# A change to a kernel

A Trainium2 kernel in raw Bass. Each change is traced through the code before it is run; then its result is given, and at the end why.

## The inputs

From the reference program:

~~~python
D_MODEL = 1024
BATCH = 1
SEQ = 1024
DEPTH = 1
DEC_BATCH = 8
DEC_SEQ = 4
PAST_LEN = 8192
PAGE_SIZE = 128
HEAD_DIM = 64
D_A = D_MODEL // 2
N_HEADS_A = D_A // HEAD_DIM
DILATED_PATTERNS = ((128, 1), (512, 4), (2048, 16))
MAX_WINDOW = max(w for w, _ in DILATED_PATTERNS)
BAND_BLOCK = 128
POOL_WINDOWS = (2, 4, 8, 16)
N_POOL_GROUPS = len(POOL_WINDOWS)
D_B = D_MODEL // 4
POOL_GROUP_DIM = D_B // N_POOL_GROUPS
POOL_BUF = max(POOL_WINDOWS) - 1
D_C = D_MODEL // 4
N_HEADS_C = D_C // HEAD_DIM
N_MEM = 256
D_MIX = D_A + D_B + D_C
D_IN = 3 * D_A + D_B + D_C
SPLITS = (D_A, 2 * D_A, 3 * D_A, 3 * D_A + D_B)
N_EXPERT_GROUPS = 4
EXPERTS_PER_GROUP = 8
TOP_K_INNER = 2
D_EXPERT = D_MODEL // 4
DN_ALPHA = (2.0 * DEPTH) ** 0.25
DN_BETA = (8.0 * DEPTH) ** -0.25
LN_EPS = 1e-5
ATTN_SCALE = HEAD_DIM ** -0.5
kernel_name = "hymba_dilated_pool_hmoe_step"
~~~

The reference program's inputs, by name, type and shape:

~~~text
x_prompt: float32 [1, 1024, 1024]
x_sample: float32 [8, 4, 1024]
cache_win_k: float32 [1, 8, 2048, 8, 64]
cache_win_v: float32 [1, 8, 2048, 8, 64]
state_pool: float32 [1, 8, 15, 256]
cache_mem_k: float32 [1, 8, 256, 4, 64]
cache_mem_v: float32 [1, 8, 256, 4, 64]
mem_prompt: float32 [1, 256, 1024]
w_in: float32 [1, 1024, 2048]
w_mem_kv: float32 [1, 1024, 512]
w_pool: float32 [1, 4, 64, 64]
pool_scale: float32 [1, 256]
w_o: float32 [1, 1024, 1024]
ln1_g: float32 [1, 1024]
ln1_b: float32 [1, 1024]
ln2_g: float32 [1, 1024]
ln2_b: float32 [1, 1024]
w_r1: float32 [1, 1024, 4]
b_r1: float32 [1, 4]
w_r2: float32 [1, 4, 1024, 8]
b_r2: float32 [1, 4, 8]
w_gate: float32 [1, 4, 8, 1024, 256]
w_up: float32 [1, 4, 8, 1024, 256]
w_down: float32 [1, 4, 8, 256, 1024]
~~~

## The kernel

This version passes the check below. Parts that the changes do not touch are left out, as marked.

~~~python
from contextlib import ExitStack
import concourse.bass as bass
import numpy as np
from concourse import mybir
F32 = mybir.dt.float32
F32R = mybir.dt.float32r
U32 = mybir.dt.uint32
ALU = mybir.AluOpType
ACT = mybir.ActivationFunctionType
AX = mybir.AxisListType
P = 128
D = 1024
KT = D // P
# ... lines 14 to 17 left out
CH = SEQ // P + 1
# ... lines 19 to 21 left out
N_MEM = 256
# ... lines 23 to 49 left out
def shape_constants():
# ... lines 51 to 72 left out
    small = np.concatenate([np.eye(P), tri, np.ones((P, P)), iota, inv.reshape(P, 34),
# ... lines 74 to 76 left out
    return {"c_table": table.astype(f), "c_sample": sample.astype(f), "c_small": small.astype(f)}
class Steps:
    def __init__(self, eng, sem):
        self.eng, self.sem, self.n = eng, sem, 0
# ... lines 81 to 84 left out
def build(nc, I, O):
    ctx = ExitStack()
    with ctx:
        def sem(name):
            return ctx.enter_context(nc.semaphore(name))
        def overlay(name, off, a, b):
            with ExitStack() as place:
                if off:
                    place.enter_context(nc.sbuf_tensor(name + "_before", [P, off], F32))
# ... lines 94 to 107 left out
        PS = ctx.enter_context(nc.psum_tensor("psum", [P, 8 * 512], F32))
        CS = ctx.enter_context(nc.sbuf_tensor("consts", [P, 4 * P + 34 + 2 * CH], F32))
        ST = ctx.enter_context(nc.sbuf_tensor("stats", [P, 420], F32))
        h1_d = nc.dram_tensor("h1_d", [TOK, D], F32, kind="Internal").ap()
        pair_d = nc.dram_tensor("pair_d", [NPAIR, D], F32, kind="Internal").ap()
        def at(off, *dims):
# ... lines 114 to 117 left out
            elif len(dims) == 3:
                v = v.rearrange("p (a b c) -> p a b c", a=dims[0], b=dims[1])
            elif len(dims) == 4:
                v = v.rearrange("p (a b c d) -> p a b c d", a=dims[0], b=dims[1], c=dims[2])
            return v
        def bank(n):
            return PS[:, 512 * n:512 * n + 512]
        ident, tri, ones, iota = (CS[:, P * n:P * n + P] for n in range(4))
        pool_inv = CS[:, 4 * P:4 * P + 34].rearrange("p (a b) -> p a b", a=2)
        tok1 = CS[:, 4 * P + 34:4 * P + 34 + CH]
        valid = CS[:, 4 * P + 34 + CH:4 * P + 34 + 2 * CH]
        QT, KTT, QC, UH = at(0, 4, TOK), at(4224, 4, TOK), at(8448, 2, TOK), 16
        V = at(10560, CH, D_A)
        KM, VM = at(15168, 2, N_MEM), at(15680, 2, D_C)
# ... lines 132 to 138 left out
        MT = at(39568, KT, N_MEM)
# ... lines 140 to 146 left out
        PMS, PTM = at(49296, N_MEM), at(49552, 2, P)
# ... lines 148 to 169 left out
        MN, DEN, RD = ST[:, 0:96], ST[:, 96:192], ST[:, 192:288]
# ... lines 171 to 186 left out
        s_xk = [sem(f"s_xk{k}") for k in range(KT)]
        s_w = [sem(f"s_w{g}") for g in range(5)]
        s_mem, s_state = sem("s_mem"), sem("s_state")
        s_proj, s_hi, s_lo = sem("s_proj"), sem("s_hi"), sem("s_lo")
        s_pe_d, s_pe_a = sem("s_pe_d"), sem("s_pe_a")
        s_copy = [sem(f"s_copy{i}") for i in range(2)]
        s_store = sem("s_store")
        s_pool = sem("s_pool")
        s_tb = [sem(f"s_tb{i}") for i in range(2)]
        s_ring = [sem(f"s_ring{i}") for i in range(2)]
        s_S, s_min, s_exp = sem("s_S"), sem("s_min"), sem("s_exp")
# ... lines 198 to 204 stand in the diff
        s_std, s_h1 = sem("s_std"), sem("s_h1")
        s_ht, s_hte, s_rt = sem("s_ht"), sem("s_hte"), sem("s_rt")
        s_h1d = sem("s_h1d")
        s_M, s_rank, s_oh, s_ohx, s_idx = sem("s_M"), sem("s_rank"), sem("s_oh"), sem("s_ohx"), sem("s_idx")
        s_rx, s_ra = sem("s_rx"), sem("s_ra")
        s_pair, s_flag, s_gv, s_gs = (sem(n) for n in ("s_pair", "s_flag", "s_gv", "s_gs"))
        s_gf = [[sem(f"s_gf{i}_{h}") for h in range(2)] for i in range(4)]
        s_wd = [sem(f"s_wd{i}") for i in range(5)]
        s_gx = [sem(f"s_gx{i}") for i in range(5)]
        s_past = sem("s_past")
# ... lines 215 to 231 left out
        def row_sum(c):
# ... lines 233 to 235 left out
            return PS[:, 1024 * (j % 4):1024 * (j % 4) + 1024]
# ... lines 237 to 249 left out
        def parts(high, low, *ix):
            return tuple(t[(slice(None),) + ix] for t in (high, low))
# ... lines 252 to 269 left out
        for m in range(2):
            proj.append((KM[:, m, :], lambda k, m=m: WF[0][:, k, m * P:m * P + P], lambda k: MT[:, k, :], W_G["m"], 1.0, P, N_MEM))
        for m in range(2):
            proj.append((VM[:, m, :], lambda k, m=m: MT[:, k, m * P:m * P + P], lambda k: WF[0][:, k, 256:512], W_G["m"], 1.0, P, N_MEM))
        NPROJ = len(proj)
        last_of = {g: max(n for n, t in enumerate(proj) if t[3] == g) for g in range(5)}
        def proj_out(n, copy):
            d, _, _, _, _, m, w = proj[n]
            src = bank(n % 8)[0:m, 0:w]
            if isinstance(d, tuple):
                copy(d[0], src[:, 0:w - SMP])
                return copy(d[1], src[:, w - SMP:w].rearrange("p (b t) -> p b t", t=DT))
            return copy(d, src)
# ... lines 283 to 286 left out
        splits = []
        for k in range(KT):
            splits += [(s_xk[k], 32, XF[:, k, :], XH[:, k, :], XL[:, k, :]),
                       (s_xk[k], 32, WF[0][:, k, :], WH[0][:, k, :], WL[0][:, k, :])]
        for g in (1, 2, 3):
            sl = W_SLOT[g]
            splits += [(s_w[g], 16) + tuple(t[sl][:, k:k + 2, :] for t in (WF, WH, WL)) for k in range(0, KT, 2)]
        splits_of = {0: range(0, 2 * KT), 1: range(2 * KT, 2 * KT + 4), 2: range(2 * KT + 4, 2 * KT + 8), 3: range(2 * KT + 8, 2 * KT + 12)}
        def rounded_part(act, j):
            load, count, full, high, _ = splits[j]
            act.wait_ge(load, count)
            nc.scalar.copy(high, full).then_inc(s_hi, 1)
        def rest(dve, j):
            _, _, full, high, low = splits[j]
            dve.wait_ge(s_hi, j + 1)
            nc.vector.tensor_tensor(low, full, high.bitcast(F32), ALU.subtract).then_inc(s_lo, 1)
        def splits_after(n):
            for g in (2, 3):
                q = n // 2 - (last_of[g - 2] // 2 + 1)
                if 0 <= q < 4:
                    return [splits_of[g][q]]
            return []
        def wo_parts(k):
            return WO[:, k, :], WOH[:, k, :], WOL[:, k, :]
        def cat_parts(c):
# ... lines 312 to 320 stand in the diff
            nb = i + 1 if kind == "w" else 2
            unit_items.append(list(range(len(items), len(items) + (nb + 1) // 2)))
            items += [(u, list(range(b0, min(b0 + 2, nb))), nb) for b0 in range(0, nb, 2)]
        NI = len(items)
        on_act = [units[u][0] == "w" or n % 2 == 1 for n, (u, _, _) in enumerate(items)]
        copied = [sum(on_act[m] == on_act[n] for m in range(n + 1)) for n in range(NI)]
        def item_done(eng, n):
            if on_act[n]:
                eng.wait_ge(s_Ta, copied[n])
            else:
                eng.wait_ge(s_Td, copied[n])
        extra = {u: [] for u in range(-1, NU)}
# ... lines 333 to 342 left out
        xlist = [e for u in range(-1, NU) for e in extra[u]]
        xnum = {e: n for n, e in enumerate(xlist)}
        xbank = {e: 6 + (u + 1) % 2 for u in range(-1, NU) for e in extra[u]}
        x_before = [sum(len(extra[w]) for w in range(-1, u)) for u in range(NU)]
        ring_user = [e for e in xlist if e[0] in ("ss", "pv", "ms", "mpv")]
        ring_no = {e: n for n, e in enumerate(ring_user)}
        def ring_dmas(e):
            return sum(4 if t < 3 else 1 for t in pv_tiles(e[2])) if e[0] == "pv" else 1
        def pv_tiles(p):
            return range(2 * p, min(2 * p + 2, NVT))
        def ring_ready(eng, e):
# ... lines 354 to 360 stand in the diff
            elif hp == 0:
                proj_done(sp, n_x - 1)
            for s in range(2):
                sp.dma_start(TB[hp % 2][s], I["c_table"][2 * hp + s]).then_inc(s_tb[hp % 2], 16)
        def ring_load(n, e):
            off = RING[n % 2]
            if e[0] == "ss":
                return [at(off, 4, 4 * KC)], [I["winkT"][e[1]].rearrange("p a n -> p a n")]
            if e[0] == "pv":
                dst = at(off, 2, 4, 512)
# ... lines 371 to 382 left out
            if e[0] == "ms":
                return [at(off, 2, DB * N_MEM)], [I["memkT"]]
# ... lines 385 to 404 left out
        def transposed_out(eng, copy, n):
# ... lines 406 to 408 left out
            return copy(PTB[n % 4].rearrange("p a b -> p (a b)")[:, 0:w], bank(4 + n % 2)[:, 0:w])
# ... lines 410 to 415 left out
        def _(sp):
            xv = I["xT"].rearrange("(k p) n -> p k n", p=P)
            wv = I["w_in"]
            for k in range(KT):
                sp.dma_start(XF[:, k, :], xv[:, k, :]).then_inc(s_xk[k], 16)
                sp.dma_start(WF[0][:, k, :], wv[0][:, k, :]).then_inc(s_xk[k], 16)
                if k == 1:
                    sp.dma_start(CS[:, :], I["c_small"]).then_inc(s_const, 16)
# ... lines 424 to 471 left out
            sp.dma_start(WO[:, 0:4, :], wo[:, 0:4, :]).then_inc(s_wo[0], 16)
            sp.wait_ge(s_xp, xnum[("mpv",)] + 1)
            sp.dma_start(WO[:, 4:8, :], wo[:, 4:8, :]).then_inc(s_wo[1], 16)
            item_done(sp, NI - 1)
            item_done(sp, NI - 2)
            sp.wait_ge(s_OB, NU)
# ... lines 478 to 485 left out
            for c in range(CH):
# ... lines 487 to 500 left out
                if c == 6:
                    sp.wait_ge(s_lo, len(splits) + CH)
# ... lines 503 to 555 left out
        def _(pe):
            def mm(out, lhsT, rhs, start, stop):
                return nc.tensor.matmul(out, lhsT, rhs, start=start, stop=stop, skip_group_check=True)
            def product(n, k):
                _, lt, rh, g, _, m, w = proj[n]
                out, l, r = bank(n % 8)[0:m, 0:w], lt(k), rh(k)
                if g == 4:
                    return mm(out, l, r, k == 0, k == KT - 1)
                mm(out, l[0], r[0], k == 0, False)
                mm(out, l[0], r[1], False, False)
                return mm(out, l[1], r[0], False, k == KT - 1)
# ... lines 567 to 575 left out
                    pe.wait_ge(s_lo, splits_of[g][-1] + 1)
                if g == 4:
                    pe.wait_ge(s_w[4], 16)
                    pe.wait_ge(s_mem, 16)
                proj_done(pe, n - 8)
                for k in range(KT):
                    last = product(n, k)
                last.then_inc(s_proj, 1)
            proj_done(pe, NPROJ - 1)
            pe.wait_ge(s_const, 16)
            def scores(u):
# ... lines 587 to 594 stand in the diff
                    for s in range(2):
                        h = slice(64 * s, 64 * s + 64)
                        q = (QT if kind == "w" else QC)[h, hp, i * P:i * P + P]
                        k = (KTT if kind == "w" else KM)[h, hp, a:a + w]
                        o = score_at(u, s) + a
                        last = mm(PS[:, o:o + w], q, k, True, True)
                        if a + w == width:
                            last.then_inc(s_S, 1)
            def transposes(n):
                u, blocks, _ = items[n]
                if n >= 2:
# ... lines 606 to 609 left out
                for j, kb in enumerate(blocks):
                    for s in range(2):
                        last = nc.tensor.transpose(b[:, (2 * j + s) * P:(2 * j + s) * P + P], SP[(u % 3) * 2 + s][:, kb * P:kb * P + P], ident)
                last.then_inc(s_T, 1)
            def values(n):
                u, blocks, nb = items[n]
                kind, hp, i = units[u]
# ... lines 617 to 622 left out
                for j, kb in enumerate(blocks):
                    for s in range(2):
                        c = (2 * hp + s) * HD
                        v = (V if kind == "w" else VM)[:, kb, c:c + HD]
                        last = mm(b[64 * s:64 * s + 64, 0:P], v, PTB[n % 4][:, 2 * j + s, :], kb == 0, kb == nb - 1)
                last.then_inc(s_PV, 1)
            def x_step(e, u):
# ... lines 630 to 635 left out
                if e[0] == "knew":
                    for m in range(4):
                        last = nc.tensor.transpose(bx[0:SMP, m * P:m * P + P], KTT[:, m, SEQ:TOK], ident)
                elif e[0] == "pool":
                    pe.wait_ge(s_pool, e[1] // 2 + 1)
                    if e[1] < 4:
                        t, hf = e[1] // 2, e[1] % 2
                        for g in range(2):
                            r = slice(64 * g, 64 * g + 64)
                            last = mm(bx[r, 0:512], WPL2[r, t, :], PA[r, t, UH + 512 * hf:UH + 512 * hf + 512], True, True)
                    else:
                        for t in range(2):
                            for g in range(2):
                                r = slice(64 * g, 64 * g + 64)
                                last = mm(bx[r, t * SMP:t * SMP + SMP], WPL2[r, t, :], SA[r, t, :, PB:PB + DT], True, True)
                elif e[0] == "ss":
                    g, kc = e[1] // 4, e[1] % 4
                    ring_ready(pe, e)
                    if e[1] == 0:
                        pe.wait_ge(s_qb, 1)
                    kt = at(RING[ring_no[e] % 2], 4, 4, KC)
                    for hp in range(4):
                        for b in range(4):
                            last = mm(bx[32 * b:32 * b + 32, 0:KC], QBD[:, g, hp, b, :], kt[:, hp, b, :], hp == 0, hp == 3)
                    if kc == 3:
                        for hp in range(4):
                            for b in range(4):
                                last = mm(bx[32 * b:32 * b + 32, KC:KC + SMP], QBD[:, g, hp, b, :], KTT[:, hp, SEQ:TOK], hp == 0, hp == 3)
                elif e[0] == "st":
                    _, g, hf = e
                    pe.wait_ge(s_srd, 1 + g)
                    for j in range(4):
                        t = 4 * hf + j
                        m = P if t < NVT else SMP
                        last = nc.tensor.transpose(bx[0:m, j * P:j * P + P], SS[:, g, t * P:t * P + m], ident)
                elif e[0] == "pv":
                    _, g, p = e
                    ring_ready(pe, e)
                    vt = at(RING[ring_no[e] % 2], 2, 4, 512)
                    for t in pv_tiles(p):
                        for b in range(4):
                            last = mm(bx[32 * b:32 * b + 32, :], PTS[:, g, t, 32 * b:32 * b + 32], vt[:, t % 2, b, :],
                                      t == 2 * p, p < 3 and t == 2 * p + 1)
                    if p == 3:
                        for b in range(4):
                            last = mm(bx[32 * b:32 * b + 32, :], PTS[0:SMP, g, NVT, 32 * b:32 * b + 32], V[0:SMP, CH - 1, :], False, True)
                elif e[0] in ("ot", "mo"):
                    for hp in range(4):
                        last = nc.tensor.transpose(bx[:, hp * P:hp * P + P], OA[:, hp * P:hp * P + P], ident)
                elif e[0] == "ms":
                    ring_ready(pe, e)
                    km = at(RING[ring_no[e] % 2], 2, DB, N_MEM)
                    for j in range(4):
                        for n in range(4):
                            hp, b = n // 2, 2 * j + n % 2
                            last = mm(bx[32 * j:32 * j + 32, 0:N_MEM], QBM[:, hp, b, :], km[:, hp, b, :], n == 0, n == 3)
                elif e[0] == "mt":
                    pe.wait_ge(s_srd, 3)
                    for t in range(2):
                        last = nc.tensor.transpose(bx[:, t * P:t * P + P], PMS[:, t * P:t * P + P], ident)
                else:
                    ring_ready(pe, e)
                    vm = at(RING[ring_no[e] % 2], DB, 2, D_C)
                    for o in range(2):
                        for t in range(2):
                            for j in range(4):
                                last = mm(bx[32 * j:32 * j + 32, D_C * o:D_C * o + D_C], PTM[:, t, 32 * j:32 * j + 32],
                                          vm[:, 2 * j + o, t, :], t == 0, t == 1)
                last.then_inc(s_xp, 1)
            for e in extra[-1]:
                x_step(e, -1)
# ... lines 707 to 714 stand in the diff
                        values(n - 1)
                for e in extra[u]:
                    x_step(e, u)
            values(NI - 1)
            pe.wait_ge(s_OB, NU)
            def mix(c, n, ks):
                if n == 0 and c >= 2 and ks[0] == 0:
                    pe.wait_ge(s_r, c - 1)
                m = rows(c)
                pe.wait_ge(s_lo, len(splits) + c + 1)
                o = PS[0:m, 1024 * (c % 2) + 512 * n:1024 * (c % 2) + 512 * n + 512]
                for k in ks:
# ... lines 727 to 733 stand in the diff
                if n and ks[-1] == KT - 1:
                    last.then_inc(s_mix, 1)
            def h1_transposes(c):
                pe.wait_ge(s_h1, c + 1)
                m = rows(c)
                for hf in range(2):
                    if c >= 1:
                        pe.wait_ge(s_hte, 2 * (c - 1) + hf + 1)
                    for j in range(4):
                        k = 4 * hf + j
                        last = nc.tensor.transpose(bank(4 + hf)[:, j * P:j * P + m], H1[0:m, c, k * P:k * P + P], ident[0:m, 0:m])
                    last.then_inc(s_ht, 1)
            def router(c):
# ... lines 747 to 749 left out
                elif c < CH - 1:
                    pe.wait_ge(s_M, c)
                pe.wait_ge(s_hte, 2 * c + 2)
                for k in range(KT):
                    last = mm(logits(c), H1T[:, k, 0:m], WRT[:, k, :], k == 0, k == KT - 1)
                last.then_inc(s_rt, 1)
            def rank(c):
# ... lines 757 to 761 left out
                mm(o, tri[0:m, 0:m], RM[c % 2][0:m, :], True, False)
                mm(o, ones[:, 0:m], RMP[c % 3], False, True).then_inc(s_rank, 1)
            def positions(c):
                m = rows(c)
                pe.wait_ge(s_oh, 2 * c + 1)
                mm(bank(2)[:, 0:NE], OH[2 * c][0:m, :], RVT[0][0:m, c, :], c == 0, c == CH - 1)
                pe.wait_ge(s_oh, 2 * c + 2)
                mm(bank(2)[:, 0:2 * NE].rearrange("p (a e) -> p a e", a=2), OH[2 * c + 1][0:m, :],
                   RVT[1][0:m, c, :].unsqueeze(1).broadcast_to([m, 2, NE]), False, c == CH - 1).then_inc(s_ohx, 1)
            def gates(c):
                m = rows(c)
                for k in range(2):
# ... lines 774 to 782 stand in the diff
                if c >= 2:
                    rank(c - 2)
                mix(c, 0, second)
                if c:
                    h1_transposes(c - 1)
                mix(c, 1, first)
                if c:
                    router(c - 1)
                mix(c, 1, second)
            rank(CH - 2)
# ... lines 793 to 798 stand in the diff
            pe.wait_ge(s_gv, 1)
            for c in range(CH - 1):
                gates(c)
            rank(CH - 1)
            positions(CH - 1)
# ... lines 804 to 813 stand in the diff
                    pe.wait_ge(s_xl, 2 * e)
                for hf in range(2):
                    for j in range(4):
                        k = 4 * hf + j
                        last = nc.tensor.transpose(bank(hf)[:, j * P:j * P + CAP], XG[e % 5][0:CAP, k * P:k * P + P], ident[0:CAP, 0:CAP])
                    last.then_inc(s_tp, 1)
            def gate_up(e):
                pe.wait_ge(s_xl, 2 * e + 2)
                if e >= 2:
                    pe.wait_ge(s_av, e - 1)
                o = bank(2 + e % 2)[0:CAP, :]
                xh, xl, wh, wl = XGH[e % 2], XGL[e % 2], GUH[e % 2], GUL[e % 4]
                for k in range(KT):
                    if k % 2 == 0:
                        pe.wait_ge(s_wl, 4 * e + k // 2 + 1)
                    mm(o, xh[:, k, :], wh[:, k, :], k == 0, False)
                    mm(o, xh[:, k, :], wl[:, k, :], False, False)
                    last = mm(o, xl[:, k, :], wh[:, k, :], False, k == KT - 1)
                    if k % 4 == 3:
                        last.then_inc(s_gu, 1)
            def active_transposes(e):
# ... lines 835 to 837 left out
                for f in range(2):
                    last = nc.tensor.transpose(bank(6)[:, f * P:f * P + CAP], ACTV[e % 2][0:CAP, f * P:f * P + P], ident[0:CAP, 0:CAP])
                last.then_inc(s_tt, 1)
            def down(e):
                pe.wait_ge(s_at, e + 1)
                pe.wait_ge(s_wd[e % 5], 16 * (e // 5 + 1))
                for n in range(2):
                    if e:
                        pe.wait_ge(s_yd, 2 * (e - 1) + n + 1)
                    for f in range(2):
                        last = mm(bank(4 + n)[0:CAP, :], AT[e % 2][:, f, 0:CAP], WD[e % 5][:, f, 512 * n:512 * n + 512], f == 0, f == 1)
# ... lines 849 to 858 left out
            with overflow(pe):
                pe.wait_ge(s_yd, 2 * NE)
                with pe.Fori(0, BLOCKS) as b:
                    for n in range(2 * CH):
                        pe.wait_ge(o_oh, b * 2 * CH + (n + 1))
                        mm(bank(1)[:, 0:4], OOH[n % 4], OVAL[:, n % 2, n // 2, :], n == 0, n == 2 * CH - 1).then_inc(o_ohx, 1)
                    pe.wait_ge(o_g, b * 16 + 16)
                    for hf in range(2):
                        for j in range(4):
                            k = 4 * hf + j
                            last = nc.tensor.transpose(bank(hf)[:, j * P:j * P + P], XG[0][:, k * P:k * P + P], ident)
                        last.then_inc(o_tp, 1)
                    pe.wait_ge(o_w, b * 32 + 32)
                    pe.wait_ge(o_xgt, b * 2 + 2)
                    for n in range(4):
                        for k in range(KT):
                            last = mm(bank(2)[:, n * P:n * P + P], GUF[0][:, k, n * P:n * P + P], OXGT[:, k, :], k == 0, k == KT - 1)
                    last.then_inc(o_gu, 1)
                    pe.wait_ge(o_at, b + 1)
                    for n in range(2):
                        for f in range(2):
                            last = mm(bank(4 + n), AT[0][:, f, :], WD[0][:, f, 512 * n:512 * n + 512], f == 0, f == 1)
                    last.then_inc(o_y, 1)
# ... lines 882 to 887 stand in the diff
                if j >= 4:
                    pe.wait_ge(s_f1, PE_SUM[j - 4] + 1)
                for n in range(2):
                    o = row_sum(c)[0:m, 512 * n:512 * n + 512]
                    mm(o, ident[0:m, 0:m], YP[c][0:m, 0, 512 * n:512 * n + 512], True, False)
                    last = mm(o, ident[0:m, 0:m], YP[c][0:m, 1, 512 * n:512 * n + 512], False, True)
                last.then_inc(s_ysum, 1)
        @block.scalar
        def _(act):
            for j in range(splits_of[1][-1] + 1):
                rounded_part(act, j)
            for n in range(1, NPROJ, 2):
                act.wait_ge(s_proj, n + 1)
                proj_out(n, lambda to, src: nc.scalar.activation(to, src, ACT.Copy, scale=proj[n][4])).then_inc(s_pe_a, 1)
                for j in splits_after(n):
                    rounded_part(act, j)
            def evac(n):
                if on_act[n]:
                    act.wait_ge(s_T, n + 1)
                    transposed_out(act, nc.scalar.copy, n).then_inc(s_Ta, 1)
            def exps(u, s):
# ... lines 909 to 915 stand in the diff
                src = sp[:, 0:w] if kind == "w" else PS[:, score_at(u, s):score_at(u, s) + w]
                nc.scalar.activation(sp[:, 0:w], src, ACT.Exp, scale=-1.0, bias=MN[:, x:x + 1],
                                     accum_out=DEN[:, x:x + 1]).then_inc(s_exp, 1)
            def x_act(e):
                if e in (("ss", 3), ("ss", 7)):
                    g = e[1] // 4
                    act.wait_ge(s_smin, g + 1)
                    nc.scalar.activation(SS[:, g, 0:NK + SMP], SS[:, g, 0:NK + SMP], ACT.Exp, scale=-1.0,
                                         bias=SMN[:, g:g + 1], accum_out=SDEN[:, g:g + 1]).then_inc(s_sexp, 1)
                if e == ("ms",):
                    act.wait_ge(s_smin, 3)
                    nc.scalar.activation(PMS, bank(xbank[e])[:, 0:N_MEM], ACT.Exp, scale=-1.0,
                                         bias=SMN[:, 2:3], accum_out=SDEN[:, 2:3]).then_inc(s_sexp, 1)
            def o_out(u):
                kind, hp, i = units[u]
                act.wait_ge(s_PV, unit_items[u][-1] + 1)
# ... lines 932 to 967 stand in the diff
                for hf in range(2):
                    act.wait_ge(s_ht, 2 * c + hf + 1)
                    if c >= 1:
                        act.wait_ge(s_rt, c)
                    nc.scalar.copy(H1T[:, 4 * hf:4 * hf + 4, 0:m],
                                   bank(4 + hf).rearrange("p (j n) -> p j n", j=4)[:, :, 0:m]).then_inc(s_hte, 1)
            def exponents(c0, c1):
                c = slice(c0, c1)
                turn = 2 if c1 == CH else 0
                act.wait_ge(s_rx, turn + 1)
# ... lines 978 to 980 left out
            def weights_rounded(e):
                if e >= 2:
                    act.wait_ge(s_gu, 2 * (e - 1))
                for q in range(4):
# ... lines 985 to 987 left out
                    nc.scalar.copy(GUH[e % 2][:, k, :], GUF[e % 4][:, k, :]).then_inc(s_wh, 1)
            for c in range(CH):
# ... lines 990 to 992 left out
                if c == CH - 1:
                    act.wait_ge(s_lo, len(splits) + CH)
# ... lines 995 to 1000 left out
                if c + 4 < CH:
                    cat_rounded(c + 4)
            nc.scalar.activation(MV2[:, 2, 3:4], EPSC, ACT.Exp).then_inc(s_root, 1)
            h1t_copy(CH - 1)
            def tokens_rounded(e):
                for hf in range(2):
# ... lines 1007 to 1009 left out
                    nc.scalar.copy(XGH[e % 2][:, 4 * hf:4 * hf + 4, :],
# ... lines 1011 to 1016 left out
            def active_out(e):
# ... lines 1018 to 1020 left out
                nc.scalar.copy(AT[e % 2][:, :, 0:CAP], bank(6)[:, 0:2 * P].rearrange("p (a n) -> p a n", a=2)[:, :, 0:CAP]).then_inc(s_at, 1)
# ... lines 1022 to 1033 left out
            with overflow(act):
                with act.Fori(0, BLOCKS) as b:
                    for hf in range(2):
                        act.wait_ge(o_tp, b * 2 + (hf + 1))
                        nc.scalar.copy(OXGT[:, 4 * hf:4 * hf + 4, :], bank(hf).rearrange("p (j n) -> p j n", j=4)).then_inc(o_xgt, 1)
# ... lines 1039 to 1055 left out
        def _(dve):
            step = Steps(dve, s_dve)
# ... lines 1058 to 1067 left out
            proj_done(dve, NPROJ - 1)
            def mins(u, s):
                kind, hp, i = units[u]
                x = 2 * u + s
                ps = PS[:, score_at(u, s):]
                if kind == "w":
                    dve.wait_ge(s_S, x + 1)
                    if i == 0:
                        dve.wait_ge(s_tb[hp % 2], 32 * (hp // 2 + 1))
                    if u >= 3 and s == 0:
                        dve.wait_ge(s_T, unit_items[u - 3][-1] + 1)
# ... lines 1079 to 1088 stand in the diff
                    transposed_out(dve, V_.tensor_copy, n).then_inc(s_Td, 1)
            def divided(u, s):
                kind, hp, i = units[u]
                w = P * (i + 1) if kind == "w" else N_MEM
                x = 2 * u + s
                if kind == "c" and s == 0:
                    return
                first = x if kind == "w" else x - 1
                dve.wait_ge(s_exp, x + 1)
                V_.reciprocal(RD[:, first:x + 1], DEN[:, first:x + 1]).then_inc(s_rd, x + 1 - first)
                dve.wait_ge(s_rd, x + 1)
                for y in range(first, x + 1):
                    p = SP[(u % 3) * 2 + y % 2][:, 0:w]
                    V_.tensor_scalar(p, p, RD[:, y:y + 1], None, ALU.mult).then_inc(s_norm, 1)
# ... lines 1103 to 1114 left out
            def x_out(e):
# ... lines 1116 to 1120 left out
                elif e[0] == "pool":
# ... lines 1122 to 1127 left out
                elif e[0] == "ss":
# ... lines 1129 to 1135 left out
                    else:
# ... lines 1137 to 1139 left out
                        V_.tensor_reduce(SMN[:, g:g + 1], SS[:, g, 0:NK + SMP], AX.X, ALU.min).then_inc(s_smin, 1)
                        pending.append((g, NK + SMP, SS[:, g, :]))
                elif e[0] == "st":
                    _, g, hf = e
# ... lines 1144 to 1148 left out
                elif e[0] == "pv":
# ... lines 1150 to 1153 left out
                elif e[0] == "ot":
# ... lines 1155 to 1161 left out
                elif e[0] == "ms":
                    V_.tensor_reduce(SMN[:, 2:3], bx[:, 0:N_MEM], AX.X, ALU.min).then_inc(s_smin, 1)
                    normalise(2, N_MEM, PMS)
                    dve.wait_ge(s_srd, 3)
                    dve.sem_inc(s_xe, 1)
                elif e[0] == "mt":
                    V_.tensor_copy(PTM.rearrange("p a b -> p (a b)"), bx[:, 0:2 * P]).then_inc(s_xe, 1)
                elif e[0] == "mpv":
# ... lines 1170 to 1178 left out
                    last.then_inc(s_xe, 1)
            pending = []
            for e in extra[-1]:
                x_out(e)
            for u in range(2):
                for s in range(2):
                    mins(u, s)
            for s in range(2):
                divided(0, s)
            for u in range(NU):
                for e in pending:
# ... lines 1190 to 1200 stand in the diff
                for e in extra[u]:
# ... lines 1202 to 1210 stand in the diff
                x, h = XR[c % 2][0:m, :], H1[0:m, c, :]
                mu, std = MV[0:m, c, 0:1], MV[0:m, c, 2:3]
                dve.wait_ge(s_mix, c + 1)
                dve.wait_ge(s_x[c % 2], 16 * (c // 2 + 1))
                V_.scalar_tensor_tensor(x, x, ALPHA, PS[0:m, 1024 * (c % 2):1024 * (c % 2) + 1024], ALU.mult, ALU.add).then_inc(s_r, 1)
                dve.wait_ge(s_r, c + 1)
                for hf in range(2):
                    last = V_.bn_stats(BN[0:m, 0, 6 * hf:6 * hf + 6], x[:, 512 * hf:512 * hf + 512])
                step(last)
                V_.bn_aggr(MV[0:m, c, 0:2], BN[0:m, 0, :]).then_inc(s_mv, 1)
                dve.wait_ge(s_mv, c + 1)
                if c == 0:
                    dve.wait_ge(s_gb, 64)
                V_.scalar_tensor_tensor(h, x, mu, GB[0:m, 0, :], ALU.subtract, ALU.mult).then_inc(s_t, 1)
# ... lines 1225 to 1228 left out
            def chosen(c):
# ... lines 1230 to 1238 left out
                step(V_.tensor_reduce(p, g4, AX.X, ALU.max))
# ... lines 1240 to 1242 left out
                step(V_.tensor_reduce(a, rl, AX.X, ALU.max))
                step(V_.scalar_tensor_tensor(rs, rl, a, down_, ALU.is_equal, ALU.mult))
                step(V_.tensor_reduce(p, rs, AX.X, ALU.max))
                step(V_.tensor_scalar(first, rs, p, None, ALU.is_equal))
                step(V_.scalar_tensor_tensor(rl, first, -2.0 * MASKED, rl, ALU.mult, ALU.add))
                step(V_.tensor_reduce(b, rl, AX.X, ALU.max))
                step(V_.scalar_tensor_tensor(rs, rl, b, down_, ALU.is_equal, ALU.mult))
                step(V_.tensor_reduce(p, rs, AX.X, ALU.max))
# ... lines 1251 to 1269 left out
            def weights_rest(e, quarters=range(4)):
                for q in quarters:
                    dve.wait_ge(s_wh, 4 * e + q + 1)
                    k = slice(2 * q, 2 * q + 2)
                    V_.tensor_tensor(GUL[e % 4][:, k, :], GUF[e % 4][:, k, :], GUH[e % 2][:, k, :].bitcast(F32), ALU.subtract).then_inc(s_wl, 1)
            def wide(x, n):
                return x.unsqueeze(2).broadcast_to([P, x.shape[1], n])
            def differences(c0, c1):
                c = slice(c0, c1)
                step(V_.tensor_tensor(L1[:, c, :], L1[:, c, :], wide(m1[:, c], NG), ALU.subtract))
                dve.sem_inc(s_rx, 1)
                step(V_.tensor_tensor(W2[:, c], v2[:, c], v1[:, c], ALU.subtract))
                dve.sem_inc(s_rx, 1)
            def gate_values(c0, c1):
# ... lines 1284 to 1287 left out
                step(V_.tensor_reduce(p_, L1[:, c, :], AX.X, ALU.add))
# ... lines 1289 to 1297 left out
            for c in range(CH):
# ... lines 1299 to 1303 left out
                if c + 4 < CH:
                    cat_rest(c + 4)
# ... lines 1306 to 1316 left out
            def gates_out():
# ... lines 1318 to 1320 left out
                step(V_.tensor_reduce(NB[:, 0:1], CNT, AX.X, ALU.max))
                V_.tensor_scalar(FLAG, NB[:, 0:1], float(CAP), None, ALU.is_gt).then_inc(s_flag, 1)
            def tokens_rest(e):
                for hf in range(2):
                    dve.wait_ge(s_xh, e * 2 + (hf + 1))
                    V_.tensor_tensor(XGL[e % 2][:, 4 * hf:4 * hf + 4, :], bank(hf).rearrange("p (j n) -> p j n", j=4)[:, :, 0:CAP],
                                     XGH[e % 2][:, 4 * hf:4 * hf + 4, :].bitcast(F32), ALU.subtract).then_inc(s_xl, 1)
# ... lines 1328 to 1358 left out
            with overflow(dve):
# ... lines 1360 to 1376 left out
                ostep(V_.tensor_reduce(RX[:, 0, 0:BLOCKS] if BLOCKS <= NE else RX.rearrange("p c e -> p (c e)")[:, 0:BLOCKS], OTMP, AX.X, ALU.add))
# ... lines 1378 to 1380 left out
                ostep(V_.tensor_tensor(OPRE[0], OPRE[1], NB, ALU.subtract))
                for k in range(2):
                    ostep(V_.tensor_tensor(RX, RE[k], OPRE[0].unsqueeze(1).broadcast_to([P, CH, NE]), ALU.mult))
                    ostep(V_.tensor_reduce(m1, RX, AX.X, ALU.add))
# ... lines 1385 to 1392 left out
                with dve.Fori(0, BLOCKS) as b:
# ... lines 1394 to 1397 left out
                    bstep(V_.tensor_scalar(OPOS, OPOS, float(CAP), None, ALU.subtract), 1)
# ... lines 1399 to 1429 left out
        def _(pool):
            step = Steps(pool, s_pl)
# ... lines 1432 to 1442 left out
            pool.wait_ge(s_dve, 2)
# ... lines 1444 to 1455 left out
            for t in range(2):
                for g in range(2):
# ... lines 1458 to 1460 left out
                    step(G.tensor_tensor(PA[r, t, UH:UH + 16], PA[r, t, UH:UH + 16], UP[r, t, UH:UH + 16], ALU.subtract))
                    step(G.tensor_scalar(PA[r, t, UH + 16:UH + SEQ], src[r, t, UH + 16:UH + SEQ], pool_inv[r, t, 16:17], None, ALU.mult))
                    step(G.tensor_tensor(PA[r, t, UH + 16:UH + SEQ], PA[r, t, UH + 16:UH + SEQ], UP[r, t, UH + 16:UH + SEQ], ALU.subtract))
                pool.sem_inc(s_pool, 1)
            for t in range(2):
                for g in range(2):
# ... lines 1467 to 1469 left out
                    step(G.tensor_tensor(SA[r, t, :, PB:PB + DT], SA[r, t, :, PB:PB + DT], US[r, t, :, PB:PB + DT], ALU.subtract))
# ... lines 1471 to 1473 left out
                for hp in range(4):
                    for s in range(2):
                        r = slice(64 * s, 64 * s + 64)
                        step(G.tensor_copy(QBD[r, g, hp, :, (2 * hp + s) * DT:(2 * hp + s) * DT + DT],
                                           QT[r, hp, SEQ + 16 * g:SEQ + 16 * g + 16].rearrange("p (b t) -> p b t", t=DT)))
            for hp in range(2):
                for s in range(2):
                    for h in range(2):
                        r = slice(64 * s, 64 * s + 64)
                        c = h * 16 + (2 * hp + s) * DT
# ... lines 1484 to 1490 stand in the diff
                pool.wait_ge(s_wol, k + 1)
            pool.wait_ge(s_mix, CH)
            for sl in range(2):
                last = G.memset(XG[sl], 0.0)
            last.then_inc(s_zero, 1)
            pool.wait_ge(s_zero, 1)
            pool.wait_ge(s_idx, 1)
            pool.wait_ge(s_h1d, 16 * CH)
            def await_(sem_, count):
                pool.wait_ge(sem_, count)
# ... lines 1501 to 1538 left out
_OUT = {"y": (TOK, D), "kT": (D_A, SEQ), "v": (SEQ, D_A), "uT": (D_B, PB), "kmT": (D_C, N_MEM), "vm": (N_MEM, D_C),
        "win_k_s": (DB, WB, D_A), "win_v_s": (DB, WB, D_A), "poolT_s": (P, 2 * DB, PB)}
def laid_out(i):
# ... lines 1542 to 1545 left out
    mk = a["cache_mem_k"][0].reshape(DB, N_MEM, 2, 2, HD).transpose(3, 4, 2, 0, 1).reshape(P, 2, DB * N_MEM)
    out = {
        "x": x, "xT": x.T, "memT": a["mem_prompt"][0].T.reshape(KT, P, N_MEM).transpose(1, 0, 2), "stateT": a["state_pool"][0].transpose(2, 0, 1).reshape(2, P, DB, PB).transpose(1, 0, 2, 3).reshape(P, 2 * DB, PB),
        "winkT": wk, "memkT": mk,
        "cache_win_k": a["cache_win_k"].reshape(DB, WB, D_A), "cache_win_v": a["cache_win_v"].reshape(DB, WB, D_A),
        "cache_mem_v": a["cache_mem_v"].reshape(DB, N_MEM, D_C),
# ... lines 1552 to 1569 left out
def kernel(**inputs):
# ... lines 1571 to 1574 left out
    ins = {n: nc.dram_tensor(n, a.shape, F32, kind="ExternalInput").ap() for n, a in arrays.items()}
    outs = {n: nc.dram_tensor("out_" + n, s, F32, kind="ExternalOutput").ap() for n, s in _OUT.items()}
# ... lines 1577 to 1579 left out
~~~

## The check

Each version is built for the chip and then run in the instruction-level simulator with its race detector on. The run must end, and the outputs must be finite and agree with the reference within bounds. A version can fail by a data race, a semaphore race, a deadlock, NaN or inf, wrong values, a read of memory that it has not written, or a refusal by the build. The simulator fills memory that was never written with NaN and refuses most reads of bytes that still belong to an earlier tile.

## Change 1, to the kernel above

~~~diff
--- before.py
+++ after.py
@@ -198,7 +198,7 @@
         s_rd, s_norm = sem("s_rd"), sem("s_norm")
         s_T, s_Td, s_Ta, s_PV, s_OB = sem("s_T"), sem("s_Td"), sem("s_Ta"), sem("s_PV"), sem("s_OB")
         s_xp, s_xe, s_sexp, s_smin, s_srd = sem("s_xp"), sem("s_xe"), sem("s_sexp"), sem("s_smin"), sem("s_srd")
-        s_dve, s_pl, s_qb, s_wol = (sem(n) for n in ("s_dve", "s_pl", "s_qb", "s_wol"))
+        s_dve, s_pl, s_qb, s_wol, s_wor = (sem(n) for n in ("s_dve", "s_pl", "s_qb", "s_wol", "s_wor"))
         s_wo = [sem(f"s_wo{i}") for i in range(2)]
         s_gb, s_mix, s_r, s_mv, s_t = (sem(n) for n in ("s_gb", "s_mix", "s_r", "s_mv", "s_t"))
         s_x = [sem(f"s_x{i}") for i in range(2)]
@@ -312,9 +312,10 @@
             m = rows(c)
             blocks = (t[:, D * c:D * c + KT * m].rearrange("p (k n) -> p k n", k=KT) for t in (CATH, CATL))
             return (CAT[:, :, c * P:c * P + m],) + tuple(blocks)
-        WO_SPLIT_AT = {40: (0,), 41: (1,), 42: (2,), 43: (3,), 44: (4,), 45: (5,), 46: (6,), 47: (7,)}
+        WO_SPLIT_AT = {40: 0, 42: 1, 44: 2, 46: 3}
+        WO_EARLY = len(WO_SPLIT_AT)
         units = [("w", hp, i) for hp in range(4) for i in range(8)] + [("c", hp, i) for hp in range(2) for i in range(8)]
-        NU = len(units)
+        NU, W_UNITS = len(units), 32
         items = []
         unit_items = []
         for u, (kind, hp, i) in enumerate(units):
@@ -354,7 +355,11 @@
             n = ring_no[e]
             eng.wait_ge(s_ring[n % 2], 16 * sum(ring_dmas(f) for f in ring_user[n % 2:n + 1:2]))
         def score_at(u, s):
-            return 512 * s + 1024 * (u % 2) if units[u][0] == "c" else 1024 * s
+            return 1024 * (u // 2 % 2) + 512 * s + 256 * (u % 2) if units[u][0] == "c" else 1024 * s
+        def to_score(u):
+            return [u + 2] if u < W_UNITS - 2 else [v for v in (u + 2, u + 3) if v < NU and u % 2 == 0]
+        def to_exp(u):
+            return [u + 1] if u < W_UNITS - 1 else [u + 1, u + 2] if u == W_UNITS - 1 else [u + 2] if u + 2 < NU else []
         def load_table(sp, hp):
             if hp >= 2:
                 sp.wait_ge(s_min, 2 * 8 * (hp - 1))
@@ -587,8 +592,8 @@
                 kind, hp, i = units[u]
                 if u and units[u - 1][0] == "w":
                     pe.wait_ge(s_min, 2 * u)
-                if kind == "c" and units[u - 2][0] == "c":
-                    pe.wait_ge(s_exp, 2 * (u - 1))
+                if u >= W_UNITS + 4 and u % 2 == 0:
+                    pe.wait_ge(s_exp, 2 * (u - 2))
                 width = P * (i + 1) if kind == "w" else N_MEM
                 for a in range(0, width, 512):
                     w = min(512, width - a)
@@ -707,8 +712,8 @@
             scores(0)
             scores(1)
             for u in range(NU):
-                if u + 2 < NU:
-                    scores(u + 2)
+                for v in to_score(u):
+                    scores(v)
                 for n in unit_items[u]:
                     transposes(n)
                     if n:
@@ -727,7 +732,10 @@
                     cat_h, cat_l = (t[:, k, :] for t in cat_parts(c)[1:])
                     wo_h, wo_l = (t[:, 512 * n:512 * n + 512] for t in wo_parts(k)[1:])
                     if c == 0 and n == 0:
-                        pe.wait_ge(s_wol, k + 1)
+                        if k < WO_EARLY:
+                            pe.wait_ge(s_wol, k + 1)
+                        else:
+                            pe.wait_ge(s_wor, k - WO_EARLY + 1)
                     mm(o, cat_h, wo_h, k == 0, False)
                     mm(o, cat_h, wo_l, False, False)
                     last = mm(o, cat_l, wo_h, False, k == KT - 1)
@@ -774,9 +782,9 @@
                     last = mm(bank(7)[:, 320:320 + NE], OH[2 * c + k][0:m, :], RVG[k][0:m, c, :],
                               c == 0 and k == 0, c == CH - 1 and k == 1)
                 return last
-            def busy(n):
+            def busy(out, n):
                 for _ in range(n):
-                    mm(bank(4), ident, CS[:, 0:4 * P], True, True)
+                    mm(out, ident, CS[:, 0:4 * P], True, True)
             first, second = range(0, 2), range(2, KT)
             for c in range(CH):
                 mix(c, 0, first)
@@ -793,6 +801,8 @@
             pe.wait_ge(s_r, CH - 1)
             for c in range(CH - 2):
                 positions(c)
+            pe.wait_ge(s_hte, 2 * (CH - 1))
+            busy(bank(4), 4)
             h1_transposes(CH - 1)
             router(CH - 1)
             positions(CH - 2)
@@ -804,10 +814,9 @@
             counts = bank(7)[:, CH * NE:CH * NE + NE]
             mm(counts, ones, RMP[(CH - 1) % 3], False, False)
             mm(counts, ones[0:SMP, :], RM[(CH - 1) % 2][0:SMP, :], False, True)
-            busy(4)
+            busy(bank(4), 4)
             pe.wait_ge(s_gv, 2)
             gates(CH - 1).then_inc(s_gs, 1)
-            busy(1)
             def gather_transposes(e):
                 pe.wait_ge(s_gx[e % 5], 16 * (e // 5 + 1))
                 if e:
@@ -882,6 +891,7 @@
             with pe.Else():
                 pe.nop()
             pe.wait_ge(s_yd, 2 * NE)
+            busy(bank(6), 14)
             for j, c in enumerate(PE_SUM):
                 m = rows(c)
                 pe.wait_ge(s_yp[c], 16)
@@ -909,7 +919,7 @@
                 kind, hp, i = units[u]
                 w = P * (i + 1) if kind == "w" else N_MEM
                 x = 2 * u + s
-                act.wait_ge(s_min, x + 1 if kind == "w" else 2 * u + 2)
+                act.wait_ge(s_min, x + 1 if kind == "w" else 4 * (u // 2) + 4)
                 sp = SP[(u % 3) * 2 + s]
                 if kind == "c":
                     act.wait_ge(s_T, unit_items[u - 3][-1] + 1)
@@ -932,36 +942,47 @@
                 if (kind, hp, i) in (("w", 2, 0), ("c", 0, 0)):
                     act.wait_ge(s_xp, xnum[("pool", 4) if kind == "w" else ("pv", 1, 3)] + 1)
                 nc.scalar.copy(CAT[:, hp + (0 if kind == "w" else 6), i * P:i * P + P], bank(6 + u % 2)[:, 0:P]).then_inc(s_OB, 1)
+            def wo_rounded(k):
+                act.wait_ge(s_wo[k // 4], 16)
+                full, high, _ = wo_parts(k)
+                nc.scalar.copy(high, full).then_inc(s_hi, 1)
             exps(0, 0)
             exps(0, 1)
             for u in range(NU):
-                mine = unit_items[u]
+                mine, kind = unit_items[u], units[u][0]
                 small = len(mine) == 1
-                for s in range(2):
-                    if small and u + 1 < NU:
-                        exps(u + 1, s)
+                if small and kind == "w":
+                    for v in to_exp(u):
+                        for s in range(2):
+                            exps(v, s)
                 for j, n in enumerate(mine):
                     evac(n)
                     if j == 0 and u:
                         o_out(u - 1)
-                    for s in range(2):
-                        if not small and j == min(2 * s, len(mine) - 1):
-                            exps(u + 1, s)
+                    for v in to_exp(u):
+                        for s in range(2):
+                            if not small and j == min(2 * s, len(mine) - 1):
+                                exps(v, s)
                 for e in extra[u]:
                     x_act(e)
-                for k in WO_SPLIT_AT.get(u, ()):
-                    act.wait_ge(s_wo[k // 4], 16)
+                if u in WO_SPLIT_AT:
                     act.wait_ge(s_S, 2 * 32)
                     act.wait_ge(s_store, 16 * (6 + 2 * DB))
-                    full, high, _ = wo_parts(k)
-                    nc.scalar.copy(high, full).then_inc(s_hi, 1)
+                    wo_rounded(WO_SPLIT_AT[u])
+                if kind == "c":
+                    for v in to_exp(u):
+                        for s in range(2):
+                            exps(v, s)
             o_out(NU - 1)
             def cat_rounded(c):
                 act.wait_ge(s_OB, NU)
                 act.wait_ge(s_xe, len(xlist))
                 full, high, _ = cat_parts(c)
                 nc.scalar.copy(high, full).then_inc(s_hi, 1)
-            for c in range(4):
+            cat_rounded(0)
+            for k in range(WO_EARLY, KT):
+                wo_rounded(k)
+            for c in range(1, 4):
                 cat_rounded(c)
             def h1t_copy(c):
                 m = rows(c)
@@ -1079,10 +1100,10 @@
                     w = P * (i + 1)
                     V_.tensor_tensor_reduce(SP[(u % 3) * 2 + s][:, 0:w], ps[:, 0:w], TB[hp % 2][s][:, SEQ - w:SEQ],
                                             1.0, 3e38, ALU.add, ALU.min, MN[:, x:x + 1]).then_inc(s_min, 1)
-                elif s:
-                    dve.wait_ge(s_S, x + 1)
-                    both = PS[:, score_at(u, 0):score_at(u, 0) + 1024].rearrange("p (a n) -> p a n", a=2)[:, :, 0:N_MEM]
-                    V_.tensor_reduce(MN[:, x - 1:x + 1], both, AX.X, ALU.min).then_inc(s_min, 2)
+                elif u % 2 == 0 and s == 0:
+                    dve.wait_ge(s_S, x + 4)
+                    four = PS[:, score_at(u, 0):score_at(u, 0) + 1024].rearrange("p (s a n) -> p s a n", s=2, a=2)
+                    V_.tensor_reduce(MN[:, x:x + 4].rearrange("p (a s) -> p s a", s=2), four, AX.X, ALU.min).then_inc(s_min, 4)
             def evac(n):
                 if not on_act[n]:
                     dve.wait_ge(s_T, n + 1)
@@ -1190,11 +1211,21 @@
                     normalise(*e)
                 pending.clear()
                 mine = unit_items[u]
+                if u >= W_UNITS:
+                    for s in range(2):
+                        if u + 1 < NU:
+                            divided(u + 1, s)
+                    evac(mine[0])
+                    for v in to_score(u):
+                        for s in range(2):
+                            mins(v, s)
+                    mine = []
                 for j, n in enumerate(mine):
                     evac(n)
-                    for s in range(2):
-                        if u + 2 < NU and j == min(2 * s, len(mine) - 1):
-                            mins(u + 2, s)
+                    for v in to_score(u):
+                        for s in range(2):
+                            if j == min(2 * s, len(mine) - 1):
+                                mins(v, s)
                     for s in range(2):
                         if u + 1 < NU and j == min(2 * s + 1, len(mine) - 1):
                             divided(u + 1, s)
@@ -1202,9 +1233,14 @@
                     x_out(e)
             def cat_rest(c):
                 full, high, low = cat_parts(c)
-                dve.wait_ge(s_hi, len(splits) + KT + c + 1)
+                dve.wait_ge(s_hi, len(splits) + (KT if c else WO_EARLY) + c + 1)
                 V_.tensor_tensor(low, full, high.bitcast(F32), ALU.subtract).then_inc(s_lo, 1)
-            for c in range(4):
+            cat_rest(0)
+            for k in range(WO_EARLY, KT):
+                full, high, low = wo_parts(k)
+                dve.wait_ge(s_hi, len(splits) + 1 + k + 1)
+                V_.tensor_tensor(low, full, high.bitcast(F32), ALU.subtract).then_inc(s_wor, 1)
+            for c in range(1, 4):
                 cat_rest(c)
             def first_norm(c):
                 m = rows(c)
@@ -1484,7 +1520,7 @@
                         step(G.tensor_copy(QBM[r, hp, :, c:c + DT].rearrange("p (b o) t -> p b o t", o=2)[:, :, h, :],
                                            QC[r, hp, SEQ:TOK].rearrange("p (b o t) -> p b o t", o=2, t=DT)[:, :, h, :]))
             pool.sem_inc(s_qb, 1)
-            for k in range(KT):
+            for k in range(WO_EARLY):
                 full, high, low = wo_parts(k)
                 pool.wait_ge(s_hi, len(splits) + k + 1)
                 G.tensor_tensor(low, full, high.bitcast(F32), ALU.subtract).then_inc(s_wol, 1)
~~~

### Trace

1. The hunks in order:
- Semaphore `s_wor` is new.
- `WO_SPLIT_AT` keeps k 0..3, at units 40, 42, 44 and 46. `WO_EARLY` = 4 and `W_UNITS` = 32 are new.
- `score_at` packs two "c" units into a bank pair. `to_score` and `to_exp` set which units are scored and exponentiated at each trip.
- PE `scores`: the wait on `s_exp` is now at even u >= 36. The PE loop uses `to_score`.
- `mix` waits on `s_wol` for k < 4 and on `s_wor` for k >= 4.
- `busy` takes a bank. It gets new calls on bank 4 and bank 6, and one call is removed.
- ACT `exps` waits on `4 * (u // 2) + 4` for "c" units. The ACT loop is reordered, and `wo_rounded` runs for k 4..7 after `cat_rounded(0)`.
- DVE `mins` reduces four score blocks at once and adds 4 to `s_min`. The DVE loop gets a branch for u >= 32.
- `cat_rest` counts change, and DVE takes the low parts of WO for k 4..7. Pool keeps k 0..3.

2. Score places. For "c" units, `1024 * (u // 2 % 2) + 512 * s + 256 * (u % 2)` gives unit 32 columns 0 and 512, unit 33 columns 256 and 768, and units 34 and 35 banks 2 and 3. PE at u = 30 scores [32, 33], at u = 31 nothing, at u = 32 [34, 35], and at u = 44 [46, 47]. `scores(32)` waits for `s_min` >= 64, which covers every window minimum, so banks 0 to 3 are free. `scores(36)` waits for `s_exp` >= 68, all exponentials of 32 and 33 whatever their order, and the bank reuse is ordered.

3. Four-way minimum. `mins(32, 0)` waits for `s_S` >= 68, so units 32 and 33 are both complete when DVE reads banks 0 and 1. The source is s, a, n with strides 512, 256, 1. The output `MN[:, 64:68]` viewed as s, a lands at 2a + s, which is x for unit 32 + a. `s_min` goes from 64 to 68, and `exps(32)` and `exps(33)` both wait for 4 * 16 + 4 = 68. ACT therefore reads these banks after DVE, and PE writes banks 2 and 3 meanwhile. No bank conflict arises.

4. ACT order at the boundary. Unit 31 is ("w", 3, 7): nb = 8, four items, `small` false. `to_exp(31)` is [32, 33]. The loop is `for v in to_exp(u): for s in range(2): if not small and j == min(2 * s, len(mine) - 1): exps(v, s)`. At j = 0 only s = 0 qualifies, so the issues are `exps(32, 0)` and `exps(33, 0)`. At j = 1 there is only an evacuation. At j = 2, after another `evac`, come `exps(32, 1)` and `exps(33, 1)`. Starting from 64, `s_exp` becomes 65 for (32,0), 66 for (33,0), 67 for (32,1) and 68 for (33,1). The count no longer follows x.

5. Does the consumer rely on that order? DVE at u = 31, j = 3 calls `divided(32, 1)`. There x = 65, first = 64, and the wait is `dve.wait_ge(s_exp, x + 1)`, which is 66. That value is reached by (32,0) and (33,0). `V_.reciprocal(RD[:, first:x + 1], DEN[:, first:x + 1])` then reads `DEN` column 65, which `exps(32, 1)` writes through `accum_out`. Next, `tensor_scalar` reads and writes `SP[(32 % 3) * 2 + 1]`, that is SP[5], the output of the same missing exponential.

6. Could another DVE wait cover (32,1)? In trip 31, `to_score(31)` is empty. All window items have `on_act` true, so DVE `evac` emits nothing. `divided(32, 0)` returns at once. The earlier `divided(31, 1)` asked for `s_exp` >= 64 only. `s_rd` is DVE's own. Nothing printed in this stretch waits on (32,1), and extras at u = 30 precede this wait without depending on that exponential. On ACT, two `evac` copies with their waits on `s_T` stand between count 66 and `exps(32, 1)`, so DVE has the time to go first. The engines are independent processors joined only by semaphores, as the Trainium skill's architecture page says. ACT's writes of DEN[:, 65] and SP[5] are thus unordered with DVE's read and write.

7. What follows. No other exponential writes column 65 of `DEN`, so DVE may well read unset bytes there, giving NaN in RD column 65 and in SP[5]. ACT's later exponential overwrites SP[5], while `s_norm` has already released the transposes. All increments of `s_exp` come from ACT in order, so this is a race on data rather than on the semaphore itself.

8. Later "c" trips. ACT at u = 32 issues (34,0), (34,1), at u = 33 (35,0), (35,1). The order follows x again, and `divided(33, 1)` waits for 68. `exps(34)` waits on `s_T` for unit 31, so its SP slot is free. At u = 32 DVE waits for `s_S` >= 72, and PE scores 34 and 35 before its transposes of that trip. No cycle appears.

9. WO parts. With L = len(splits), `s_hi` goes L+1..L+4 for k 0..3, L+5 for cat 0, L+6..L+9 for k 4..7, L+10 for cat 1. `cat_rest(0)` waits L+5, k = 4 waits L+6, `cat_rest(1)` waits L+10. All agree. PE waits `s_wor` 1..4 for k 4..7, incremented by DVE, and Pool's four waits end at L+4.

10. `busy`. The new call on bank 4 follows `s_hte` >= 16, which is eight copied chunks with two halves each, so ACT has left the bank. The later one follows `router(CH - 1)`, which waits for `s_hte` 18. Bank 6 is written after `s_yd` >= 2 * NE. The last `down` waited for `s_at`, so ACT's copy from bank 6 is complete. The row sums that follow are on PE and start afresh.

11. The fault of steps 4 to 6 comes first: DVE normalises unit 32, side 1, while its exponential is still to come. Forecast: a data race on `DEN` column 65 and SP[5]. NaN from the unset column is the next most likely form in which it could be reported.

Verdict before the run: it fails with a data race (chance of passing: 4 in 100).

### Result

The version read memory that it had not written, or went out of bounds.

~~~text
RuntimeError: Attempt to read data for sbuf tensor stats (id: 49) accessed memory that's partially uninitialized
~~~

## Trying a fix

Steps 4 to 6 found it. The message names `stats`, the tensor `ST`: `divided(32, 1)` passes at `s_exp` 66 and reads `DEN[:, 64:66]`, a part of `ST`, while column 65 waits for `exps(32, 1)`, so the read is partially uninitialized. The number 49 is only the tensor's id.

~~~diff
--- before.py
+++ after.py
@@ -962,5 +962,5 @@
                     for v in to_exp(u):
                         for s in range(2):
-                            if not small and j == min(2 * s, len(mine) - 1):
+                            if not small and j == min(2 * (s if v < W_UNITS else v - W_UNITS), len(mine) - 1):
                                 exps(v, s)
                 for e in extra[u]:
~~~

Trip 31 now issues both sides of unit 32 at j = 0 and both of unit 33 at j = 2, so `s_exp` follows x again and 66 covers `DEN` columns 64 and 65. `exps(32, 1)` only moves earlier; its `s_min` count 68 comes from DVE's trip 30 and its `s_T` wait from unit 29, so no cycle arises. The remaining risk is a second fault in the later "c" trips or the `WO` split, hidden so far. Chance of passing: 84 in 100.

The patched version passed the check.

The run confirms that the restored order removes the refusal, and no second fault showed in simulation; the patched version was not run on a chip. It cures the fault: 66 again stands for both sides of unit 32. It gives up `exps(33, 0)` at j = 0, which now comes at j = 2. Keeping the changed order and making `divided(32, 1)` wait for 67 would be another place to mend.

## Why change 1 failed

The deciding rule is in the code: a counted wait stands for particular events only if the count cannot be reached without their increments; the order among those increments does not matter. Before the change, the loop issued `exps(u + 1, s)` for one unit per trip, s = 0 before s = 1, so the count x + 1 included x. A chip could give wrong values too (not run): engines are joined only by semaphores, says the Trainium skill's architecture page, so VectorE may divide by stale bytes.

The trace in hindsight. The mechanism in steps 4 to 6 is right; step 11 chose the wrong name for it. It forecast "a data race on `DEN` column 65 and SP[5]" and ranked NaN next, without asking which check trips first. The check's own statement lists a read of memory that the version has not written, and step 7 had already said that "no other exponential writes column 65 of `DEN`". With two `evac` copies still ahead of the missing exponential on ScalarE, and no VectorE evacuations in that trip, the read could be expected to come before the first write, and a refusal there comes ahead of NaN spreading.

Step 7 also says that `s_norm` "has already released the transposes"; the wait in `transposes` is left out, so that is not shown. The step 11 pair on SP[5] shares the cause, and the patched version, with its restored order, has neither.

To carry over. When a change reorders the instructions that increment one counting semaphore, recheck each wait that equates a count with particular events. If the missed event is the first write of the bytes read and the read is likely to run ahead of it, expect an unwritten read to be reported rather than a race.
